# A change to a kernel

A Trainium2 kernel in Tile for eight cores. Each change is traced through the code before it is run; then its result is given, and at the end why.

## The reference

~~~python
import math
import jax, jax.numpy as jnp
from jax import lax
import numpy as np
D_MODEL = 1024
BATCH = 1
SEQ = 512
DEPTH = 1
CHUNK = 64
Q_BLOCK = 128
FOX_HEADS = 8
FOX_HEAD_DIM = 64
FOX_WIDTH = FOX_HEADS * FOX_HEAD_DIM
DIFF_HEADS = 4
DIFF_HALF_DIM = 64
DIFF_HEAD_DIM = 2 * DIFF_HALF_DIM
DIFF_WIDTH = DIFF_HEADS * DIFF_HEAD_DIM
MIX_WIDTH = FOX_WIDTH + DIFF_WIDTH
IN_COLS = 3 * FOX_WIDTH + FOX_HEADS + 3 * DIFF_WIDTH
PEER_HEADS = 8
PEER_N_KEYS = 128
PEER_N_EXPERTS = PEER_N_KEYS * PEER_N_KEYS
PEER_HALF_DIM = 128
PEER_QUERY_DIM = 2 * PEER_HALF_DIM
PEER_TOPK = 16
PEER_TOKEN_BLOCK = 128
RMS_EPS = 1e-6
kernel_name = "hybrid_fox_diffattn_peer_block"
def _rmsnorm(x, g):
    xf = x.astype(jnp.float32)
    y = xf * lax.rsqrt(jnp.mean(xf * xf, axis=-1, keepdims=True) + RMS_EPS)
    return (y * g.astype(jnp.float32)).astype(x.dtype)
def _alibi_slopes(n):
    return jnp.asarray([2.0 ** (-8.0 * (i + 1) / n) for i in range(n)], dtype=jnp.float32)
def _sweep(body, n_blocks):
    out = lax.map(body, jnp.arange(n_blocks))
    nb, b, h, qb, dv = out.shape
    return out.transpose(1, 0, 3, 2, 4).reshape(b, nb * qb, h * dv)
def _forgetting_attention(q, k, v, log_f):
    seq = q.shape[2]
    scale = FOX_HEAD_DIM ** -0.5
    c = jnp.cumsum(log_f, axis=-1)
    key_pos = jnp.arange(seq)
    def body(i):
        start = i * Q_BLOCK
        qb = lax.dynamic_slice_in_dim(q, start, Q_BLOCK, axis=2)
        cq = lax.dynamic_slice_in_dim(c, start, Q_BLOCK, axis=2)
        t = start + jnp.arange(Q_BLOCK)
        logits = (jnp.einsum('bhqd,bhkd->bhqk', qb, k).astype(jnp.float32) * scale
                  + (cq[..., :, None] - c[..., None, :]))
        mask = key_pos[None, :] <= t[:, None]
        p = jax.nn.softmax(jnp.where(mask, logits, -jnp.inf), axis=-1)
        return jnp.einsum('bhqk,bhkd->bhqd', p.astype(v.dtype), v)
    return _sweep(body, seq // Q_BLOCK)
def _differential_attention(q1, k1, q2, k2, v, lam, lambda_init, subln_g):
    seq = q1.shape[2]
    scale = DIFF_HALF_DIM ** -0.5
    slopes = _alibi_slopes(DIFF_HEADS)
    key_pos = jnp.arange(seq)
    def body(i):
        start = i * Q_BLOCK
        q1b = lax.dynamic_slice_in_dim(q1, start, Q_BLOCK, axis=2)
        q2b = lax.dynamic_slice_in_dim(q2, start, Q_BLOCK, axis=2)
        t = start + jnp.arange(Q_BLOCK)
        dist = jnp.abs(t[:, None] - key_pos[None, :]).astype(jnp.float32)
        alibi = -slopes[:, None, None] * dist[None]
        mask = (key_pos[None, :] // CHUNK) <= (t[:, None] // CHUNK)
        l1 = jnp.einsum('bhqd,bhkd->bhqk', q1b, k1).astype(jnp.float32) * scale + alibi
        l2 = jnp.einsum('bhqd,bhkd->bhqk', q2b, k2).astype(jnp.float32) * scale + alibi
        a1 = jax.nn.softmax(jnp.where(mask, l1, -jnp.inf), axis=-1)
        a2 = jax.nn.softmax(jnp.where(mask, l2, -jnp.inf), axis=-1)
        attn = a1 - lam * a2
        o = jnp.einsum('bhqk,bhkd->bhqd', attn.astype(v.dtype), v)
        return _rmsnorm(o, subln_g) * (1.0 - lambda_init)
    return _sweep(body, seq // Q_BLOCK)
def _peer(xn, w_q, sub_keys, u_tab, v_tab):
    b, s, d = xn.shape
    blocks = xn.reshape(-1, PEER_TOKEN_BLOCK, d)
    def body(xb):
        q = (xb @ w_q).reshape(PEER_TOKEN_BLOCK, PEER_HEADS, 2, PEER_HALF_DIM)
        sc = jnp.einsum('thpd,hpkd->thpk', q, sub_keys).astype(jnp.float32)
        s1, i1 = lax.top_k(sc[:, :, 0], PEER_TOPK)
        s2, i2 = lax.top_k(sc[:, :, 1], PEER_TOPK)
        cand = (s1[..., :, None] + s2[..., None, :]).reshape(PEER_TOKEN_BLOCK, PEER_HEADS, -1)
        cidx = (i1[..., :, None] * PEER_N_KEYS + i2[..., None, :]).reshape(PEER_TOKEN_BLOCK, PEER_HEADS, -1)
        top_s, pos = lax.top_k(cand, PEER_TOPK)
        eidx = jnp.take_along_axis(cidx, pos, axis=-1)
        g = jax.nn.softmax(top_s, axis=-1).astype(xb.dtype)
        u_sel = jnp.take(u_tab, eidx, axis=0)
        hid = jax.nn.gelu(jnp.einsum('thkd,td->thk', u_sel, xb), approximate=False) * g
        v_sel = jnp.take(v_tab, eidx, axis=0)
        return jnp.einsum('thk,thkd->td', hid, v_sel)
    return lax.map(body, blocks).reshape(b, s, d)
def setup_float32(seed: int = 0) -> dict:
    key = jax.random.key(0)
    ks = jax.random.split(key, 17)
    f32 = jnp.float32
    n = lambda k, shape, sc: jax.random.normal(k, shape, f32) * sc
    return {
        "x": n(ks[0], (BATCH, SEQ, D_MODEL), 1.0),
        "norm1_g": 1.0 + n(ks[1], (DEPTH, D_MODEL), 0.02),
        "w_in": n(ks[2], (DEPTH, D_MODEL, IN_COLS), D_MODEL ** -0.5),
        "b_f": 2.5 + n(ks[3], (DEPTH, FOX_HEADS), 0.5),
        "lambda_q1": n(ks[4], (DEPTH, DIFF_HALF_DIM), 0.1),
        "lambda_k1": n(ks[5], (DEPTH, DIFF_HALF_DIM), 0.1),
        "lambda_q2": n(ks[6], (DEPTH, DIFF_HALF_DIM), 0.1),
        "lambda_k2": n(ks[7], (DEPTH, DIFF_HALF_DIM), 0.1),
        "subln_g": 1.0 + n(ks[8], (DEPTH, DIFF_HEAD_DIM), 0.02),
        "w_out": n(ks[9], (DEPTH, MIX_WIDTH, D_MODEL), MIX_WIDTH ** -0.5),
        "norm2_g": 1.0 + n(ks[10], (DEPTH, D_MODEL), 0.02),
        "peer_w_q": n(ks[11], (DEPTH, D_MODEL, PEER_HEADS * PEER_QUERY_DIM), D_MODEL ** -0.5),
        "peer_sub_keys": n(ks[12], (DEPTH, PEER_HEADS, 2, PEER_N_KEYS, PEER_HALF_DIM), PEER_HALF_DIM ** -0.5),
        "peer_u": n(ks[13], (DEPTH, PEER_N_EXPERTS, D_MODEL), D_MODEL ** -0.5),
        "peer_v": n(ks[14], (DEPTH, PEER_N_EXPERTS, D_MODEL), 0.5),
        "final_g": 1.0 + n(ks[15], (D_MODEL,), 0.02),
    }
def reference_float32(x, norm1_g, w_in, b_f, lambda_q1, lambda_k1, lambda_q2, lambda_k2,
              subln_g, w_out, norm2_g, peer_w_q, peer_sub_keys, peer_u, peer_v, final_g):
    b, s, _ = x.shape
    split_pts = np.cumsum([FOX_WIDTH, FOX_WIDTH, FOX_WIDTH, FOX_HEADS, DIFF_WIDTH, DIFF_WIDTH])
    h = x
    for layer in range(DEPTH):
        xn = _rmsnorm(h, norm1_g[layer])
        proj = xn @ w_in[layer]
        qa, ka, va, fa, qb, kb, vb = jnp.split(proj, split_pts, axis=-1)
        heads_a = lambda t: t.reshape(b, s, FOX_HEADS, FOX_HEAD_DIM).transpose(0, 2, 1, 3)
        log_f = jax.nn.log_sigmoid((fa + b_f[layer]).astype(jnp.float32)).transpose(0, 2, 1)
        out_a = _forgetting_attention(heads_a(qa), heads_a(ka), heads_a(va), log_f)
        heads_b = lambda t: t.reshape(b, s, DIFF_HEADS, DIFF_HEAD_DIM).transpose(0, 2, 1, 3)
        qb_h, kb_h, vb_h = heads_b(qb), heads_b(kb), heads_b(vb)
        lambda_init = 0.8 - 0.6 * math.exp(-0.3 * layer)
        lam = (jnp.exp(jnp.sum(lambda_q1[layer].astype(jnp.float32) * lambda_k1[layer].astype(jnp.float32)))
               - jnp.exp(jnp.sum(lambda_q2[layer].astype(jnp.float32) * lambda_k2[layer].astype(jnp.float32)))
               + lambda_init)
        out_b = _differential_attention(
            qb_h[..., :DIFF_HALF_DIM], kb_h[..., :DIFF_HALF_DIM],
            qb_h[..., DIFF_HALF_DIM:], kb_h[..., DIFF_HALF_DIM:],
            vb_h, lam, lambda_init, subln_g[layer])
        mixed = jnp.concatenate([out_a, out_b], axis=-1)
        h = h + mixed @ w_out[layer]
        hn = _rmsnorm(h, norm2_g[layer])
        h = h + _peer(hn, peer_w_q[layer], peer_sub_keys[layer], peer_u[layer], peer_v[layer])
    return _rmsnorm(h, final_g)
_drawn_inputs = setup_float32
def setup_float32(seed=0):
    import zlib
    import numpy as np
    out = dict(_drawn_inputs(seed))
    spreads = {}
    factors = {}
    for name, (base, spread) in spreads.items():
        noise = np.random.default_rng([zlib.crc32(name.encode()), seed]).standard_normal(out[name].shape)
        drawn = base * np.exp(spread * noise) if base else spread * noise
        out[name] = __import__('jax').numpy.asarray(drawn.astype(out[name].dtype))
    for name, factor in factors.items():
        out[name] = (out[name] * factor).astype(out[name].dtype)
    return out
def setup_inputs():
    return {k: jnp.asarray(v).astype(jnp.bfloat16) for k, v in setup_float32(0).items()}
def reference(**inputs):
    out = reference_float32(**{k: v.astype(jnp.float32) for k, v in inputs.items()})
    return jax.tree.map(lambda v: v.astype(jnp.bfloat16), out)
~~~

## The kernel

This version passes the check below.

~~~python
from concourse import mybir
import concourse.bass as bass
import ml_dtypes
from contextlib import ExitStack
import numpy as np
ALU = mybir.AluOpType
AF = mybir.ActivationFunctionType
BF = mybir.dt.bfloat16
F32 = mybir.dt.float32
U32 = mybir.dt.uint32
F16 = mybir.dt.float16
EPS = 1e-6
BIG = 3e38
NEG = -1e30
ALL = [list(range(8))]
RECTS = ((0, 1, 16), (1, 2, 8), (2, 4, 5), (4, 8, 3), (8, 16, 1))
NCAND = sum((b - a) * n for a, b, n in RECTS)
def input_shard_spec():
    s = ("core_a", "core_b", "hbm")
    return {
        "b_f": (None, s),
        "w_out": (None, None, s),
        "norm2_g": (None, s),
        "peer_w_q": (None, None, s),
        "peer_sub_keys": (None, s, None, None, None),
        "peer_u": (None, s, None),
        "peer_v": (None, s, None),
    }
def _consts():
    bf = ml_dtypes.bfloat16
    t = np.arange(128)
    tri = np.where(t[None, :] >= t[:, None], -8.0, 0.0).astype(np.float32)
    neg = np.where(np.arange(128)[None, :] > np.arange(128)[:, None], NEG, 0.0).astype(bf)
    u = np.arange(128) % 16
    s = np.arange(128) // 16
    sel = np.zeros((128, 8, 128), np.float32)
    for k in range(8):
        for p in range(128):
            sel[p, k, 16 * k + p % 16] = 1.0
    exp8 = (s[None, :] == np.arange(8)[:, None]).astype(bf)
    dbias = np.zeros((8, 128, 768), np.float32)
    for r in range(8):
        head, par = r // 2, r % 2
        slope = 2.0 ** (-2 * (head + 1))
        for tile, off, n in ((par, 0, 256), (3 - par, 256, 512)):
            q = tile * 128 + np.arange(128)[:, None]
            k = np.arange(n)[None, :]
            b = -8.0 * slope * np.abs(q - k)
            dbias[r, :, off:off + n] = np.where(k // 64 <= q // 64, b, NEG)
    m2 = (u[:, None] == u[None, :]).astype(np.float32) / 1024.0
    cb = np.zeros((128, 384), bf)
    cb[:, 0:128] = np.eye(128)
    cb[:, 128:256] = neg
    cb[0:8, 256:384] = exp8
    return dict(cb=cb, tri=tri, m2=m2, sel=sel.astype(bf), dbias=dbias)
def kernel(tc, ins, outs):
    with tc.manual_schedule():
        _kernel(tc, ins, outs)
def _kernel(tc, ins, outs):
    nc = tc.nc
    V, S, T, P = nc.vector, nc.scalar, nc.tensor, nc.gpsimd
    dram = {k: nc.inline_tensor(v, name="c_" + k) for k, v in _consts().items()}
    X = mybir.AxisListType.X
    stack = ExitStack()
    block = {}
    def open_exchanges(dsts):
        stack.close()
        block["cc"] = stack.enter_context(tc.collective(replica_groups=ALL, shared_outs=dsts, sems=len(dsts)))
        block["n"] = 0
    def exchange(dst, src, pat, rearrange=False, **kw):
        cc = block["cc"]
        sem = cc.sems[block["n"]]
        block["n"] += 1
        kw["rearrange" if rearrange else "repeat"] = pat
        inc = cc.remote_dma_broadcast_einops(dst, src, remote_sem=sem, **kw)
        cc.wait_inc(sem, inc, acquire=[dst])
    AG = "R p f -> S p R f"
    with tc.sbuf_pool(name="sb", bufs=1) as sb, tc.psum_pool(name="ps", bufs=1) as ps:
        cnt = [0]
        def bank(tag="a", bufs=4, shape=(128, 512), dt=F32):
            cnt[0] += 1
            return ps.tile(list(shape), dt, name=f"ps{cnt[0]}", tag=tag, bufs=bufs)
        def f2(name, shape=(128, 512), dt=F32):
            cnt[0] += 1
            return sb.tile(list(shape), dt, name=f"{name}_{cnt[0]}", tag="f2", bufs=8)
        def big(name, shape=(128, 8, 512)):
            return sb.tile(list(shape), BF, name=name, tag="t8", bufs=4)
        def small(name, n, dt=F32, bufs=4):
            cnt[0] += 1
            return sb.tile([128, n], dt, name=f"{name}_{cnt[0]}", tag=name, bufs=bufs)
        xT = big("xT")
        cb = sb.tile([128, 384], BF, name="cb")
        S.dma_start(cb[:], dram["cb"][:, :])
        S.dma_start(xT[:], ins["x"][0], transpose=True)
        S.preload_act_table_set("natural_log_exp_and_others")
        rows = sb.tile([8, 128], BF, name="rows")
        P.dma_start(rows[:], ins["norm1_g"][0].rearrange("(k p) -> k p", p=128))
        pid = nc.sync.partition_id()
        warm = sb.tile([128, 512], BF, name="warm")
        V.memset(warm[:], 0.0)
        ones = sb.tile([128, 128], BF, name="ones")
        V.memset(ones[:], 1.0)
        mean1024 = sb.tile([128, 128], BF, name="mean1024")
        V.memset(mean1024[:], 1.0 / 1024)
        mean128 = sb.tile([128, 128], BF, name="mean128")
        V.memset(mean128[:], 1.0 / 128)
        warm_bank = ["g", 2]
        def keep_warm(n):
            junk = bank(*warm_bank)
            for _ in range(n):
                T.matmul(junk[:], lhsT=ones[:], rhs=warm[:], start=True, stop=True)
        pt_ = T.partition_id()
        sp0 = (pt_ % 2) * 128
        sp1 = 384 - (pt_ % 2) * 128
        keep_warm(4)
        ident, neg, exp8 = cb[:, 0:128], cb[:, 128:256], cb[0:8, 256:384]
        bfc = sb.tile([128, 1], BF, name="bfc")
        P.dma_start(bfc[:], ins["b_f"][0:1, :].to_broadcast([128, 1]))
        lamr = sb.tile([128, 4, 64], BF, name="lamr")
        for i, k in enumerate(("lambda_q1", "lambda_k1", "lambda_q2", "lambda_k2")):
            P.dma_start(lamr[:, i, :], ins[k][0:1, :].to_broadcast([128, 64]))
        rows2 = sb.tile([2, 128], BF, name="rows2")
        P.dma_start(rows2[0:1, :], ins["norm2_g"][0:1, :])
        P.dma_start(rows2[1:2, :], ins["subln_g"][0:1, :])
        fg8 = sb.tile([8, 128], BF, name="fg8")
        P.dma_start(fg8[:], ins["final_g"].rearrange("(k p) -> k p", p=128))
        W = sb.tile([128, 8, 577], BF, name="W", tag="w9", bufs=2)
        w = ins["w_in"][0]
        tri = sb.tile([128, 128], F32, name="tri")
        dmask = sb.tile([128, 768], F32, name="dmask", tag="eq", bufs=1)
        def load_w(*parts):
            for o, src, n in parts:
                nc.sync.dma_start(W[:, :, o:o + n], w[:, bass.ds(src, n)].rearrange("(k p) c -> p k c", p=128))
        load_w((576, pid + 1536, 1), (0, pid * 64, 64), (64, pid * 64 + 512, 64), (256, (pid // 2) * 128 + 2056, 128))
        nc.sync.dma_start(tri[:], dram["tri"][:, :])
        load_w((128, (pid // 2) * 128 + 1544, 128), (384, pid * 64 + 1024, 64), (448, (pid // 2) * 128 + 2568, 128))
        nc.sync.dma_start(dmask[:], dram["dbias"][bass.ds(pid, 1)].rearrange("a p f -> (a p) f"))
        skT = sb.tile([128, 256], BF, name="skT")
        nc.sync.dma_start(skT[:], ins["peer_sub_keys"][0, 0].rearrange("a k c -> (a k) c"), transpose=True)
        UT = [sb.tile([128, 8, 512], BF, name=f"UT{r}", tag="uv", bufs=5) for r in range(4)]
        def load_u(r, a=0, b=512):
            nc.sync.dma_start(UT[r][:, :, a:b], ins["peer_u"][0][r * 512 + a:r * 512 + b, :], transpose=True)
        load_u(0)
        load_u(1, 0, 256)
        wof = sb.tile([128, 8, 128], BF, name="wof")
        for t in range(2):
            nc.sync.dma_start(wof[t * 64:(t + 1) * 64], ins["w_out"][0][0:512, :].rearrange("(h p) c -> p h c", p=64))
        wod = sb.tile([128, 4, 128], BF, name="wod")
        nc.sync.dma_start(wod[:], ins["w_out"][0][512:1024, :].rearrange("(h p) c -> p h c", p=128))
        wq = sb.tile([128, 8, 256], BF, name="wq")
        def load_wq():
            V.memset(wq[:, :, 0:1], 0.0)
            nc.sync.dma_start(wq[:], ins["peer_w_q"][0].rearrange("(k p) c -> p k c", p=128))
        sel = sb.tile([128, 8, 128], BF, name="sel")
        m2 = sb.tile([128, 128], F32, name="m2")
        Vt = [sb.tile([128, 4, 1024], BF, name=f"Vt{r}", tag="uv", bufs=5) for r in range(4)]
        def load_v(r, tiles=range(4)):
            if r < 3:
                V.memset(Vt[r][:, tiles[0], 0:1], 0.0)
            for j in tiles:
                i = r * 4 + j
                nc.sync.dma_start(Vt[r][:, j, :], ins["peer_v"][0][i * 128:(i + 1) * 128, :])
            if r == 1:
                nc.sync.dma_start(sel[:], dram["sel"][:, :, :])
                nc.sync.dma_start(m2[:], dram["m2"][:, :])
        onef = sb.tile([128, 128], F32, name="onef")
        V.memset(onef[:], 1.0)
        vv = sb.tile([128, 4, 256], BF, name="vv")
        V.memset(vv[:, :, 0:64], 1.0)
        epst = sb.tile([128, 1], F32, name="epst")
        V.memset(epst[:], EPS)
        pv = V.partition_id()
        def rstd_of(out, mean_square):
            S.activation(out, mean_square, AF.Ln, bias=epst[0:out.shape[0], :])
            S.activation(out, out, AF.Exp, scale=-0.5)
        pt = bank("s", 2)
        T.matmul(pt[:, 0:8], lhsT=rows[:], rhs=ident[0:8, 0:8], start=True, stop=True)
        keep_warm(13)
        gcol = sb.tile([128, 10], F32, name="gcol")
        V.tensor_copy(gcol[:, 0:8], pt[:, 0:8])
        sq = big("sq")
        rbp = bank("s", 2)
        rb = f2("rb")
        xg = big("xg")
        def gain(k):
            V.tensor_scalar(xg[:, k, :], xT[:, k, :], gcol[:, k:k + 1], None, ALU.mult)
        def square(k, eng):
            if eng is S:
                S.activation(sq[:, k, :], xT[:, k, :], AF.Square)
            else:
                eng.tensor_tensor(sq[:, k, :], xT[:, k, :], xT[:, k, :], ALU.mult)
        for k in range(8):
            gain(k)
        for k in (6, 7):
            square(k, P)
        for k in range(8):
            if k < 4:
                square(k, S)
            elif k < 6:
                square(k, V)
        iotj = sb.tile([128, 128, 16], BF, name="iotj")
        P.iota(iotj[:], [[1, 128], [0, 16]], base=0, channel_multiplier=0, allow_small_or_imprecise_dtypes=True)
        iotc = sb.tile([128, NCAND, 16], BF, name="iotc")
        P.iota(iotc[:], [[1, NCAND], [0, 16]], base=0, channel_multiplier=0, allow_small_or_imprecise_dtypes=True)
        identf = sb.tile([128, 128], F32, name="identf")
        V.tensor_copy(identf[:], ident)
        ident16 = sb.tile([128, 128], F16, name="ident16")
        V.tensor_copy(ident16[:], ident)
        pqk = bank()
        pf = bank("g", 2)
        T.matmul(pf[:, 0:12], lhsT=ones[:], rhs=warm[:, 0:12], start=True, stop=False, skip_group_check=True)
        def forget(ks):
            for k in ks:
                for tt in range(4):
                    T.matmul(pf[:, tt:tt + 1], lhsT=xg[:, k, tt * 128:(tt + 1) * 128], rhs=W[:, k, 576:577], start=False,
                             stop=(k == 7), skip_group_check=True)
        def qk(ks):
            for k in ks:
                T.matmul(pqk[:], lhsT=W[:, k, 0:128], rhs=xg[:, k, :], start=(k == 0), stop=(k == 7))
        def sums(ks):
            for k in ks:
                for tt in range(4):
                    T.matmul(pf[:, 8 + tt:9 + tt], lhsT=sq[:, k, tt * 128:(tt + 1) * 128], rhs=mean1024[:, 0:1], start=False,
                             stop=(k == 5), skip_group_check=True)
        forget((0, 1))
        sums((0,))
        forget((2, 3))
        sums((1,))
        forget((4, 5))
        sums((6, 2))
        forget((6, 7))
        qk(range(1))
        sums((3, 7, 4, 5))
        rc = sb.tile([128, 4], F32, name="rc")
        rstd_of(rc[:], pf[:, 8:12])
        scratch = sb.tile([128, 2304], F32, name="scratch", tag="w9", bufs=2)
        gate, cpr = scratch[:, 0:512], scratch[:, 512:1024]
        zf = sb.tile([128, 4], F32, name="zf")
        V.tensor_tensor(zf[:], pf[:, 0:4], rc[:], ALU.mult)
        V.tensor_scalar(zf[:], zf[:], bfc[:, 0:1], None, ALU.add)
        az = sb.tile([128, 4], F32, name="az")
        V.scalar_tensor_tensor(az[:], zf[:], -1.0, zf[:], ALU.mult, ALU.max)
        S.activation(az[:], az[:], AF.Exp, scale=-1.0)
        S.activation(az[:], az[:], AF.Ln, bias=1.0)
        dgr = scratch[:, 1280:1792].rearrange("p (a f) -> p a f", a=4)
        dgh = dgr.bitcast(BF).rearrange("p a (c f) -> p a c f", c=2)
        for t in range(4):
            V.tensor_scalar(dgh[:, t, 0, :], identf[:], rc[:, t:t + 1], None, ALU.mult)
        for t in range(4):
            V.scalar_tensor_tensor(dgh[:, t, 1, :], identf[:], rc[:, t:t + 1], dgh[:, t, 0, :], ALU.mult, ALU.subtract)
        def project_in(p, o, ks=range(8)):
            for k in ks:
                T.matmul(p[:], lhsT=W[:, k, o:o + 128], rhs=xg[:, k, :], start=(k == 0), stop=(k == 7))
        qk(range(1, 8))
        pdk, pdq = bank(), bank()
        project_in(pdk, 256, range(4))
        for t in range(4):
            for c in range(2):
                T.matmul(rbp[:, t * 128:(t + 1) * 128], lhsT=ones[:], rhs=dgh[:, t, c, :], start=(c == 0), stop=(c == 1))
        S.activation(rb[:], rbp[:], AF.Copy)
        project_in(pdk, 256, range(4, 8))
        qT = sb.tile([64, 512], BF, name="qT")
        kT = sb.tile([64, 512], BF, name="kT")
        sgcol = sb.tile([128, 1], F32, name="sgcol")
        lamt = sb.tile([128, 1], F32, name="lamt")
        lam = lamt[:, 0:1]
        lj = scratch[:, 1024:1152].rearrange("p (a b) -> p a b", a=2)
        l2 = sb.tile([128, 2], F32, name="l2")
        for i in range(2):
            P.tensor_tensor(lj[:, i, :], lamr[:, 2 * i, :], lamr[:, 2 * i + 1, :], ALU.mult)
        V.tensor_reduce(l2[:], lj, X, ALU.add)
        for t, o in enumerate((sp0, sp1)):
            for k in range(8):
                T.matmul(pdq[:, t * 128:(t + 1) * 128], lhsT=W[:, k, 128:256], rhs=xg[:, k, bass.ds(o, 128)], start=(k == 0), stop=(k == 7))
        pt2 = bank("g", 2)
        T.matmul(pt2[:, 0:2], lhsT=rows2[:], rhs=ident[0:2, 0:2], start=True, stop=True)
        lf = sb.tile([128, 8], F32, name="lf")
        V.scalar_tensor_tensor(lf[:, 0:4], zf[:], 0.0, az[:], ALU.min, ALU.subtract)
        V.tensor_scalar(lf[:, 5:6], lf[:, 0:1], -8.0, None, ALU.mult)
        for i in (1, 2):
            V.scalar_tensor_tensor(lf[:, 5 + i:6 + i], lf[:, i:i + 1], -8.0, lf[:, 4 + i:5 + i], ALU.mult, ALU.add)
        for tt in range(4):
            sl = slice(tt * 128, (tt + 1) * 128)
            if tt % 2:
                S.activation(cpr[:, sl], tri[:], AF.Identity, scale=lf[:, tt:tt + 1], bias=lf[:, 4 + tt:5 + tt])
            else:
                V.tensor_scalar(cpr[:, sl], tri[:], lf[:, tt:tt + 1], lf[:, 4 + tt:5 + tt] if tt else 0.0, ALU.mult, ALU.add)
        V.tensor_tensor(qT[:], pqk[0:64, :], rb[0:64, :], ALU.mult)
        V.tensor_tensor(kT[:], pqk[64:128, :], rb[64:128, :], ALU.mult)
        kd = sb.tile([128, 512], BF, name="kd")
        V.tensor_tensor(kd[:], pdk[:], rb[:], ALU.mult)
        qd = sb.tile([128, 2, 128], BF, name="qd")
        sl0 = (pv % 2) * 128
        sl1 = 384 - (pv % 2) * 128
        V.tensor_tensor(qd[:, 0, :], pdq[:, 0:128], rb[:, bass.ds(sl0, 128)], ALU.mult)
        V.tensor_tensor(qd[:, 1, :], pdq[:, 128:256], rb[:, bass.ds(sl1, 128)], ALU.mult)
        V.tensor_copy(gcol[:, 8:10], pt2[:, 0:2])
        V.tensor_scalar(sgcol[:], gcol[:, 9:10], 1.0 - 0.2, None, ALU.mult)
        S.activation(l2[:], l2[:], AF.Exp)
        nb2 = {"a": 4, "s": 2, "g": 2}
        fsp, fes, dsp, dps, dfs, dgs_, tps, pvs = {}, {}, {}, {}, {}, {}, {}, {}
        pT0 = sb.tile([128, 3, 128], BF, name="pT0", tag="Gs", bufs=2)
        pT1 = sb.tile([128, 4, 2, 128], BF, name="pT1", tag="Gs", bufs=2)
        def val(tt, tag):
            pvs[tt] = bank(tag, nb2[tag])
            for k in range(8):
                T.matmul(pvs[tt][:, 0:192], lhsT=xg[:, k, tt * 128:(tt + 1) * 128], rhs=W[:, k, 384:576], start=(k == 0), stop=(k == 7))
        def val_out(tt):
            S.activation(vv[:, tt, 64:256], pvs[tt][:, 0:192], AF.Copy, scale=rc[:, tt:tt + 1])
        def fox_scores(tt, tag):
            n = (tt + 1) * 128
            fsp[tt] = sp = bank(tag, nb2[tag])
            T.matmul(sp[:, 0:n], lhsT=qT[:, tt * 128:n], rhs=kT[:, 0:n], start=True, stop=False, skip_group_check=True)
            T.matmul(sp[:, tt * 128:n], lhsT=ident, rhs=neg, start=False, stop=True, skip_group_check=True)
        def diff_scores(s_, n, tag):
            for c in range(2):
                dsp[s_, c] = bank(tag, nb2[tag])
                T.matmul(dsp[s_, c][:, 0:n], lhsT=qd[c * 64:(c + 1) * 64, s_, :], rhs=kd[c * 64:(c + 1) * 64, 0:n], start=True, stop=True)
        def fox_max(tt):
            n = (tt + 1) * 128
            e = f2(f"ef{tt}")
            st = small("st", 4, bufs=8)
            V.tensor_tensor_reduce(out=e[:, 0:n], in0=fsp[tt][:, 0:n], in1=gate[:, 0:n], scale=-0.125, scalar=BIG, op0=ALU.add, op1=ALU.min,
                                   accum_out=st[:, 0:1])
            fes[tt] = e, st
        def fox_exp(tt):
            n = (tt + 1) * 128
            e, st = fes[tt]
            fes[tt] = pb = small("pb", 512, BF, 4)
            S.activation(pb[:, 0:n], e[:, 0:n], AF.Exp, scale=-1.0, bias=st[:, 0:1])
        def diff_max(s_, c, n, off):
            e = f2(f"ed{s_}{c}")
            st = small("st", 4, bufs=8)
            V.tensor_tensor_reduce(out=e[:, 0:n], in0=dsp[s_, c][:, 0:n], in1=dmask[:, off:off + n], scale=-0.125, scalar=BIG,
                                   op0=ALU.add, op1=ALU.min, accum_out=st[:, 0:1])
            dfs[s_, c] = e, st
        def diff_exp(s_, c, n):
            e, st = dfs[s_, c]
            dps[s_, c] = p = f2(f"pd{s_}{c}", (128, 512), F16)
            S.activation(p[:, 0:n], e[:, 0:n], AF.Exp, scale=-1.0, bias=st[:, 0:1], accum_out=st[:, 1:2])
        def diff_scale(s_):
            for c in range(2):
                st = dfs[s_, c][1]
                V.reciprocal(st[:, 2:3], st[:, 1:2])
                dgs_[s_, c] = d = small("dg16", 128, F16, 4)
                if c:
                    V.tensor_tensor(st[:, 2:3], st[:, 2:3], lam, ALU.mult)
                V.tensor_scalar(d[:], ident16[:], st[:, 2:3], None, ALU.mult)
        def fox_transpose(tt, tp, o):
            for kb in range(tt + 1):
                T.transpose(tp[:, o + kb, :], fes[tt][:, kb * 128:(kb + 1) * 128], ident)
        exs = [sb.tile([128, 256], BF, name=f"exs{h}") for h in range(2)]
        exg = [sb.tile([128, 8, 256], BF, name=f"exg{h}", tag="Gr", bufs=4) for h in range(2)]
        ops, pds, ods, rsds, osqs = {}, {}, {}, {}, {}
        def fox_av(h, tag):
            ops[h] = op = bank(tag, nb2[tag])
            if h == 0:
                T.matmul(op[:, 0:256], lhsT=vv[:, 0, 0:128], rhs=pT0[:, 0:2, :], start=True, stop=False, skip_group_check=True)
                T.matmul(op[:, 128:256], lhsT=vv[:, 1, 0:128], rhs=pT0[:, 2, :], start=False, stop=True, skip_group_check=True)
            else:
                for kb in range(4):
                    lo = 0 if kb < 3 else 1
                    T.matmul(op[:, lo * 128:256], lhsT=vv[:, kb, 0:128], rhs=pT1[:, kb, lo:2, :], start=(kb == 0), stop=(kb == 3),
                             skip_group_check=True)
        def fox_inv(h):
            op = ops[h]
            oz = sb.tile([128, 256], F32, name=f"oz{h}", tag="oz", bufs=1)
            S.activation(oz[64:128, 0:256], op[0:64, 0:256], AF.Ln)
            S.activation(oz[64:128, 0:256], oz[64:128, 0:256], AF.Exp, scale=-1.0)
            ops[h] = op, oz
        def fox_norm(h):
            op, oz = ops[h]
            for t in range(2):
                sl = slice(t * 128, (t + 1) * 128)
                V.tensor_tensor(exs[h][t * 64:(t + 1) * 64, 0:128], op[64:128, sl], oz[64:128, sl], ALU.mult)
        def diff_transpose(s_, n, tag):
            tps[s_] = tp = bank(tag, nb2[tag], (128, 4, 128))
            for kb in range(n // 128):
                for c in range(2):
                    T.matmul(tp[:, kb, :], lhsT=dps[s_, c][:, kb * 128:(kb + 1) * 128], rhs=dgs_[s_, c][:], start=(c == 0), stop=(c == 1))
        def diff_out(s_, n):
            nb = n // 128
            pds[s_] = pd = sb.tile([128, 4, 128], BF, name=f"pd{s_}", tag="pd", bufs=2)
            V.tensor_copy(pd[:, 0:nb, :], tps[s_][:, 0:nb, :])
        def diff_av(s_, n, tag):
            nb = n // 128
            ods[s_] = od = bank(tag, nb2[tag])
            for kb in range(nb):
                T.matmul(od[:, 0:128], lhsT=vv[:, kb, 128:256], rhs=pds[s_][:, kb, :], start=(kb == 0), stop=(kb == nb - 1))
        def diff_square(s_, tag):
            osq = sb.tile([128, 128], BF, name=f"osq{s_}")
            S.activation(osq[:], ods[s_][:, 0:128], AF.Square)
            osqs[s_] = ssp = bank(tag, nb2[tag])
            T.matmul(ssp[:, 0:128], lhsT=mean128[:], rhs=osq[:], start=True, stop=True)
        def diff_rstd(s_):
            rsds[s_] = rsd = sb.tile([128, 128], F32, name=f"rsd{s_}")
            rstd_of(rsd[:], osqs[s_][:, 0:128])
        def diff_norm(s_):
            V.scalar_tensor_tensor(exs[s_][:, 128:256], ods[s_][:, 0:128], sgcol[:, 0:1], rsds[s_][:], ALU.mult, ALU.mult)
        hs, hts = f2("hs"), f2("hts")
        hgx = [sb.tile([128, 260], BF, name=f"hgx{h}") for h in range(2)]
        hgT = big("hgT", (128, 2, 8, 260))
        hnT = big("hnT")
        rs2 = sb.tile([128, 4], F32, name="rs2")
        rc2 = sb.tile([128, 4], F32, name="rc2")
        qhi = sb.tile([128, 2, 2, 256], BF, name="qhi")
        qlo = sb.tile([128, 2, 2, 256], BF, name="qlo")
        def project(h):
            hl = slice(h * 256, (h + 1) * 256)
            hp = [bank(), bank()]
            for r in range(8):
                for t in range(2):
                    T.matmul(hp[t][:, 0:128], lhsT=wof[t * 64:(t + 1) * 64, r, :], rhs=exg[h][t * 64:(t + 1) * 64, r, 0:128],
                             start=(r == 0), stop=False)
            for t in range(2):
                for r in range(8):
                    if (r % 2 if h == 0 else 1 - r % 2) == t:
                        T.matmul(hp[t][:, 0:128], lhsT=wod[:, r // 2, :], rhs=exg[h][:, r, 128:256], start=False, stop=(r >= 6))
                tl = slice(h * 256 + t * 128, h * 256 + (t + 1) * 128)
                V.tensor_tensor(hs[:, tl], hp[t][:, 0:128], xT[:, bass.ds(pv, 1), tl].rearrange("p a f -> p (a f)"), ALU.add)
            V.tensor_scalar(hgx[h][:, 0:256], hs[:, hl], gcol[:, 8:9], None, ALU.mult)
        def project_out(h):
            hl = slice(h * 256, (h + 1) * 256)
            hsq = sb.tile([128, 256], BF, name=f"hsq{h}")
            S.activation(hsq[:], hs[:, hl], AF.Square)
            sp2 = bank("s" if h == 0 else "g", 2)
            for t in range(2):
                T.matmul(sp2[:, t:t + 1], lhsT=hsq[:, t * 128:(t + 1) * 128], rhs=mean1024[:, 0:1], start=True, stop=True)
            V.tensor_copy(hgx[h][:, 256:258], sp2[:, 0:2])
            V.tensor_tensor(hgx[h][:, 258:260], sp2[:, 0:2], hgx[h][:, 256:258], ALU.subtract)
            exchange(hgT[:, h], hgx[h][:], AG)
        def residual(h):
            hl = slice(h * 256, (h + 1) * 256)
            htp = bank("g", 2)
            for t in range(2):
                T.transpose(htp[:, t * 128:(t + 1) * 128], hs[:, h * 256 + t * 128:h * 256 + (t + 1) * 128], identf[:])
            S.activation(hts[:, hl], htp[:, 0:256], AF.Copy)
        rbps, qps = {}, {}
        rbs = f2("rbs")
        def renorm_a(h):
            cl = slice(2 * h, 2 * h + 2)
            V.tensor_reduce(rs2[:, cl], hgT[:, h, :, 256:260].rearrange("p r (a c) -> p c r a", a=2), mybir.AxisListType.XY, ALU.add)
            rstd_of(rs2[:, cl], rs2[:, cl])
            dgs = f2("dgs", (128, 2, 2, 128), BF)
            for t in range(2):
                r = rs2[:, 2 * h + t:2 * h + t + 1]
                V.tensor_scalar(dgs[:, t, 0, :], identf[:], r, None, ALU.mult)
                V.scalar_tensor_tensor(dgs[:, t, 1, :], identf[:], r, dgs[:, t, 0, :], ALU.mult, ALU.subtract)
            rbps[h] = dgs
        def queries(h):
            qps[h] = qp = bank("a", 4, (128, 2, 256))
            for p in range(2):
                for k in range(8):
                    T.matmul(qp[:, p, :], lhsT=wq[:, k, p * 128:(p + 1) * 128], rhs=hgT[:, h, k, 0:256], start=(k == 0), stop=(k == 7))
        def rows_out(h):
            hl = slice(h * 256, (h + 1) * 256)
            dgs = rbps[h]
            rbp2 = bank("g", 2)
            for t in range(2):
                for c in range(2):
                    T.matmul(rbp2[:, t * 128:(t + 1) * 128], lhsT=ones[:], rhs=dgs[:, t, c, :], start=(c == 0), stop=(c == 1))
            S.activation(rbs[:, hl], rbp2[:, 0:256], AF.Copy)
            hn = sb.tile([128, 256], BF, name=f"hn{h}")
            V.scalar_tensor_tensor(hn[:], hs[:, hl], gcol[:, 8:9], rbp2[:, 0:256], ALU.mult, ALU.mult)
            exchange(hnT[:, :, hl], hn[:], AG)
        def queries_out(h):
            S.activation(qhi[:, h], qps[h][:], AF.Copy)
            V.tensor_tensor(qlo[:, h], qps[h][:], qhi[:, h], ALU.subtract)
        scs = []
        def scores(pair):
            sc = bank("s", 2, (128, 2, 2, 128))
            scs.append(sc)
            for h in range(2):
                sl = slice(h * 128, (h + 1) * 128)
                for p in range(2):
                    T.matmul(sc[:, h, p, :], lhsT=qhi[:, pair, p, sl], rhs=skT[:, p * 128:(p + 1) * 128], start=True, stop=False)
                    T.matmul(sc[:, h, p, :], lhsT=qlo[:, pair, p, sl], rhs=skT[:, p * 128:(p + 1) * 128], start=False, stop=True)
        st_ = [dict() for _ in range(4)]
        def route_a(qq):
            d = st_[qq]
            sc = scs[qq // 2][:, qq % 2]
            m = sb.tile([128, 2, 16], F32, name=f"m{qq}", tag="m", bufs=2)
            ix = sb.tile([128, 2, 16], U32, name=f"ix{qq}", tag="ix", bufs=2)
            tmp = sb.tile([128, 2, 128], F32, name=f"tm{qq}", tag="tm", bufs=2)
            for p in range(2):
                V.max(m[:, p, 0:8], sc[:, p, :])
            for p in range(2):
                V.match_replace(tmp[:, p, :], m[:, p, 0:8], sc[:, p, :], -BIG)
            for p in range(2):
                V.max_index(ix[:, p, 0:8], m[:, p, 0:8], sc[:, p, :])
            yield
            for p in range(2):
                V.max(m[:, p, 8:16], tmp[:, p, :])
            for p in range(2):
                V.max_index(ix[:, p, 8:16], m[:, p, 8:16], tmp[:, p, :])
            ca = small("ca", NCAND, bufs=2)
            ce = small("ce", NCAND, bufs=2)
            cd = sb.tile([128, 2, 16], F32, name=f"cd{qq}", tag="cd", bufs=2)
            def rects(eng, dst, src):
                o = 0
                for a, b, n in RECTS:
                    eng.tensor_tensor(dst[:, o:o + (b - a) * n].rearrange("p (a n) -> p a n", n=n),
                                      src[:, 0, a:b].unsqueeze(2).to_broadcast([128, b - a, n]),
                                      src[:, 1, 0:n].unsqueeze(1).to_broadcast([128, b - a, n]), ALU.add)
                    o += (b - a) * n
            rects(V, ca, m)
            yield
            tv = small("tv", 16, bufs=2)
            ti = small("ti", 16, U32, 2)
            ca2 = small("ca2", NCAND, bufs=2)
            V.max(tv[:, 0:8], ca[:])
            V.match_replace(ca2[:], tv[:, 0:8], ca[:], -BIG)
            V.max_index(ti[:, 0:8], tv[:, 0:8], ca[:])
            V.max(tv[:, 8:16], ca2[:])
            dd = sb.tile([128, 4, 16], F32, name=f"d{qq}", tag="d", bufs=2)
            V.max_index(ti[:, 8:16], tv[:, 8:16], ca2[:])
            yield
            V.tensor_scalar(cd[:, 0, :], ix[:, 0, :], 128.0, None, ALU.mult)
            V.tensor_copy(cd[:, 1, :], ix[:, 1, :])
            rects(P, ce, cd)
            V.tensor_scalar(dd[:, 0, :], tv[:], tv[:, 0:1], None, ALU.subtract)
            S.activation(dd[:, 1, :], dd[:, 0, :], AF.Tanh, scale=rc2[:, qq:qq + 1])
            tf = small("tf", 16, BF, 2)
            V.tensor_copy(tf[:], ti[:])
            eq = sb.tile([128, NCAND, 16], BF, name=f"eq{qq}", tag="eqb", bufs=1)
            V.tensor_tensor(eq[:], iotc[:], tf[:].unsqueeze(1).to_broadcast([128, NCAND, 16]), ALU.is_equal)
            ep = sb.tile([128, NCAND, 16], F32, name=f"ep{qq}", tag="eq", bufs=1)
            P.tensor_tensor(ep[:], eq[:], ce[:].unsqueeze(2).to_broadcast([128, NCAND, 16]), ALU.mult)
            z = small("z", 2, bufs=2)
            pk = sb.tile([128, 3, 16], BF, name=f"pk{qq}", tag="pk", bufs=2)
            V.tensor_scalar(dd[:, 2, :], dd[:, 1, :], -1.0, 1.0, ALU.mult, ALU.add)
            V.reciprocal(dd[:, 2, :], dd[:, 2, :])
            V.scalar_tensor_tensor(dd[:, 3, :], dd[:, 1, :], 1.0, dd[:, 2, :], ALU.add, ALU.mult, accum_out=z[:, 0:1])
            V.reciprocal(z[:, 1:2], z[:, 0:1])
            V.tensor_scalar(pk[:, 2, :], dd[:, 3, :], z[:, 1:2], None, ALU.mult)
            d.update(ep=ep, pk=pk)
        routes = [route_a(q) for q in range(4)]
        def finish_routes(qq):
            for _ in routes[qq]:
                pass
        def route_b(qq):
            ep, pk = st_[qq]["ep"], st_[qq]["pk"]
            code = small("co", 16, U32, 2)
            with nc.allow_low_precision(reason="one nonzero integer below 2**14 per row"):
                V.tensor_reduce(code[:], ep[:].rearrange("p c k -> p k c"), X, ALU.add)
            ij = sb.tile([128, 2, 16], U32, name=f"ij{qq}", tag="ij", bufs=2)
            V.tensor_scalar(ij[:, 0, :], code[:], 7, None, ALU.logical_shift_right)
            V.tensor_scalar(ij[:, 1, :], code[:], 127, None, ALU.bitwise_and)
            V.tensor_copy(pk[:, 0:2, :], ij[:])
        hid = [big("hid0"), big("hid1")]
        def hidden(i):
            hh = bank()
            for k in range(8):
                T.matmul(hh[:], lhsT=UT[i // 4][:, k, (i % 4) * 128:(i % 4 + 1) * 128], rhs=hnT[:, k, :], start=(k == 0), stop=(k == 7))
            S.activation(hid[i // 8][:, i % 8, :], hh[:], AF.Gelu)
        NRAW = 3
        raw = {}
        def hidden_raw(i, h):
            if h == 0:
                raw[i] = bank()
            for k in range(8):
                T.matmul(raw[i][:, h * 256:(h + 1) * 256], lhsT=UT[i // 4][:, k, (i % 4) * 128:(i % 4 + 1) * 128], rhs=hgT[:, h, k, 0:256],
                         start=(k == 0), stop=(k == 7))
        def hidden_out(i):
            t = f2("hr")
            V.tensor_tensor(t[:], raw[i][:], rbs[:], ALU.mult)
            S.activation(hid[i // 8][:, i % 8, :], t[:], AF.Gelu)
        cp = bank("s", 2)
        T.matmul(cp[:], lhsT=onef[:], rhs=cpr, start=True, stop=True)
        S.activation(gate, cp[:], AF.Copy)
        diff_scores(0, 256, "g")
        diff_max(0, 0, 256, 0)
        diff_exp(0, 0, 256)
        diff_max(0, 1, 256, 0)
        diff_exp(0, 1, 256)
        fox_scores(0, "a")
        fox_scores(1, "a")
        fox_max(0)
        fox_exp(0)
        fox_max(1)
        fox_exp(1)
        diff_scores(1, 512, "a")
        val(0, "s")
        val(1, "s")
        V.scalar_tensor_tensor(lam, l2[:, 1:2], -(0.8 - 0.6), l2[:, 0:1], ALU.add, ALU.subtract)
        diff_scale(0)
        diff_max(1, 0, 512, 256)
        val_out(0)
        val_out(1)
        diff_exp(1, 0, 512)
        tp0 = bank("a", 4, (128, 4, 128), BF)
        diff_transpose(0, 256, "a")
        fox_transpose(0, tp0, 0)
        fox_transpose(1, tp0, 1)
        fox_scores(2, "a")
        fox_scores(3, "s")
        V.tensor_copy(pT0[:], tp0[:, 0:3, :])
        diff_out(0, 256)
        diff_av(0, 256, "g")
        fox_av(0, "g")
        diff_max(1, 1, 512, 256)
        fox_max(2)
        diff_square(0, "s")
        fox_inv(0)
        diff_rstd(0)
        val(2, "a")
        val(3, "a")
        keep_warm(1)
        fox_max(3)
        fox_norm(0)
        diff_norm(0)
        diff_exp(1, 1, 512)
        open_exchanges([exg[0][:], exg[1][:], hgT[:, 0], hgT[:, 1], hnT[:, :, 0:256], hnT[:, :, 256:512]])
        exchange(exg[0][:], exs[0][:], AG)
        fox_exp(2)
        diff_scale(1)
        fox_exp(3)
        val_out(2)
        val_out(3)
        diff_transpose(1, 512, "a")
        tp2 = bank("a", 4, (128, 4, 128), BF)
        fox_transpose(2, tp2, 0)
        tp3 = bank("s", 2, (128, 4, 128), BF)
        fox_transpose(3, tp3, 0)
        keep_warm(1)
        diff_out(1, 512)
        S.activation(pT1[:, 0:3, 0, :], tp2[:, 0:3, :], AF.Copy)
        V.tensor_copy(pT1[:, :, 1, :], tp3[:])
        load_wq()
        project(0)
        diff_av(1, 512, "g")
        fox_av(1, "g")
        diff_square(1, "s")
        project_out(0)
        fox_inv(1)
        diff_rstd(1)
        fox_norm(1)
        diff_norm(1)
        exchange(exg[1][:], exs[1][:], AG)
        residual(0)
        keep_warm(2)
        renorm_a(0)
        V.tensor_scalar(rc2[:, 0:2], rs2[:, 0:2], 0.5, None, ALU.mult)
        queries(0)
        project(1)
        queries_out(0)
        hidden_raw(0, 0)
        rows_out(0)
        project_out(1)
        load_v(0, range(2))
        hidden_raw(1, 0)
        residual(1)
        scores(0)
        hidden_raw(2, 0)
        renorm_a(1)
        next(routes[0])
        queries(1)
        rows_out(1)
        V.tensor_scalar(rc2[:, 2:4], rs2[:, 2:4], 0.5, None, ALU.mult)
        queries_out(1)
        next(routes[0])
        hidden_raw(0, 1)
        hidden_raw(1, 1)
        hidden_raw(2, 1)
        scores(1)
        S.preload_act_table_set("gelu_and_others")
        for i in range(NRAW):
            hidden_out(i)
        load_u(1, 256, 512)
        load_u(2)
        load_u(3)
        def send_routes(qq):
            tp = bank("s" if qq == 3 else "g", 2, (128, 4, 128), BF)
            T.transpose(tp[0:48, 0, :], st_[qq]["pk"][:].rearrange("p a b -> p (a b)"), ident)
            pkT = sb.tile([48, 128], BF, name=f"pkT{qq}", tag="pkT", bufs=2)
            S.activation(pkT[:], tp[0:48, 0, :], AF.Copy)
            own = owns[qq]
            exchange(own[:].rearrange("p a b -> p (a b)"), pkT[:], "R (w k) (S u) -> S (R k) (w u)", True, sizes=dict(u=16, k=16))
            st_[qq]["own"] = own
        def onehots(qq):
            own = st_[qq]["own"]
            def bc(i):
                return own[:, i, :].unsqueeze(1).to_broadcast([128, 128, 16])
            AB = sb.tile([128, 2, 128, 16], BF, name=f"AB{qq}", tag="w9", bufs=2)
            A, B = AB[:, 0], AB[:, 1]
            V.tensor_tensor(A, iotj[:], bc(0), ALU.is_equal)
            V.tensor_tensor(B, iotj[:], bc(1), ALU.is_equal)
            V.tensor_tensor(A, A, bc(2), ALU.mult)
            st_[qq]["AB"] = (A, B)
        def gates(qq, cs):
            A, B = st_[qq]["AB"]
            if 0 in cs:
                st_[qq]["Gs"] = sb.tile([128, 128, 16], BF, name=f"Gs{qq}", tag="Gs", bufs=2)
            Gs = st_[qq]["Gs"]
            for c in cs:
                gp = bank(*(("a", 4) if c % 2 else ("g", 2)), (128, 4, 128))
                for u in range(4):
                    T.matmul(gp[:, u, :], lhsT=B[:, :, c * 4 + u], rhs=A[:, :, c * 4 + u], start=True, stop=True)
                S.activation(Gs[:, :, c * 4:(c + 1) * 4], gp[:].rearrange("p u i -> p i u"), AF.Copy)
            if 3 in cs:
                Gr = Grs[qq]
                exchange(Gr[:], Gs[:].rearrange("p (c i) u -> p c (i u)", c=8), "R p S f -> S p R f", True)
                st_[qq]["Gr"] = Gr
        def gate_hidden(qq, z):
            gv = st_[qq]["Gr"][:].rearrange("p R (i u) -> p i R u", u=16)
            hv = hid[z][:, :, qq * 128:(qq + 1) * 128].rearrange("p i (R u) -> p i R u", R=8)
            V.tensor_tensor(hv, hv, gv[:, z * 8:(z + 1) * 8], ALU.mult)
        def outputs(qq, half, between=None):
            sl = slice(qq * 128, (qq + 1) * 128)
            if half == 0:
                st_[qq]["os"] = f2("os", (128, 1024), BF)
                st_[qq]["rv"] = rvs[qq]
            osb, rv = st_[qq]["os"], st_[qq]["rv"]
            lo = half * 512
            for n in ((256, 128, 128) if qq == 3 and half == 1 else (512,)):
                hl = slice(lo, lo + n)
                ov = bank()
                for i in range(16):
                    if between and i == 3:
                        between()
                    T.matmul(ov[:, 0:n], lhsT=hid[i // 8][:, i % 8, sl], rhs=Vt[i // 4][:, i % 4, hl], start=(i == 0), stop=(i == 15))
                S.activation(osb[:, hl], ov[:, 0:n], AF.Copy)
                if qq == 3:
                    exchange(rv[:, hl], osb[:, hl], "R (S u) d -> S (R u) d", True, sizes=dict(u=16))
                lo += n
            if qq < 3 and half == 1:
                exchange(rv[:].rearrange("p (r d) -> p r d", r=8), osb[:], "R (S u) (s d) -> S (s u) R d", True, sizes=dict(u=16, s=8))
        def finish_a(qq):
            rv = st_[qq]["rv"]
            s2 = small("s2", 2, bufs=2)
            jk = small("jk", 128, BF, 2)
            h2 = small("h2", 128, bufs=2)
            if qq < 3:
                V.tensor_reduce(h2[:], rv[:].rearrange("p (r d) -> p d r", r=8), X, ALU.add)
                V.tensor_tensor(h2[:], h2[:], hown[:, qq, :], ALU.add)
                V.tensor_tensor_reduce(out=jk[:], in0=h2[:], in1=h2[:], scale=1.0, scalar=0.0, op0=ALU.mult, op1=ALU.add, accum_out=s2[:, 0:1])
            else:
                pr = bank("s", 2)
                T.matmul(pr[:, 0:128], lhsT=identf[:], rhs=hown[:, qq, :], start=True, stop=False)
                for s in range(8):
                    if s == 4:
                        finish_b(2)
                    T.matmul(pr[:, 0:128], lhsT=sel[:, s, :], rhs=rv[:, s * 128:(s + 1) * 128], start=False, stop=(s == 7))
                S.activation(jk[:], pr[:, 0:128], AF.Square, accum_out=s2[:, 0:1])
                V.tensor_tensor(h2[:], pr[:, 0:128], fgs[:], ALU.mult)
            st_[qq].update(h2=h2, s2=s2)
        def finish_b(qq):
            sl = slice(qq * 128, (qq + 1) * 128)
            h2, s2 = st_[qq]["h2"], st_[qq]["s2"]
            pm = bank("g" if qq == 3 else "s", 2)
            T.matmul(pm[:, 0:1], lhsT=m2[:], rhs=s2[:, 0:1], start=True, stop=True)
            rstd_of(s2[:, 1:2], pm[:, 0:1])
            y = small("y", 128, BF, 2)
            if qq == 3:
                S.activation(y[:], h2[:], AF.Copy, scale=s2[:, 1:2])
            else:
                V.scalar_tensor_tensor(y[:], h2[:], s2[:, 1:2], fgs[:], ALU.mult, ALU.mult)
            yg = ygs[qq]
            exchange(yg[:], y[:], "R (s u) d -> S (R u) (s d)", sizes=dict(u=16))
            nc.sync.dma_start(outs[0][0][sl, :], yg[:])
        fgp = bank("g", 2)
        T.matmul(fgp[:, 0:128], lhsT=exp8, rhs=fg8[:], start=True, stop=True)
        fgs = sb.tile([128, 128], F32, name="fgs")
        S.activation(fgs[:], fgp[:, 0:128], AF.Copy)
        hown = sb.tile([128, 4, 128], F32, name="hown")
        owns = [sb.tile([128, 3, 16], BF, name=f"own{q}") for q in range(4)]
        Grs = [sb.tile([128, 8, 256], BF, name=f"Gr{q}", tag="Gr", bufs=4) for q in range(4)]
        rvs = [sb.tile([128, 1024], BF, name=f"rv{q}") for q in range(4)]
        ygs = [sb.tile([128, 1024], BF, name=f"yg{q}") for q in range(4)]
        flat = "p a b -> p (a b)"
        def hid_range(a, b):
            for i in range(a, b):
                hidden(i)
        finish_routes(0)
        next(routes[1])
        hid_range(NRAW, 5)
        route_b(0)
        hid_range(5, 6)
        finish_routes(1)
        open_exchanges([hown[:].rearrange(flat), owns[0][:].rearrange(flat), owns[1][:].rearrange(flat), Grs[0][:],
                        owns[2][:].rearrange(flat), Grs[1][:], owns[3][:].rearrange(flat), rvs[0][:], Grs[2][:], rvs[1][:], Grs[3][:],
                        ygs[0][:], rvs[2][:], ygs[1][:], rvs[3][:, 0:512], rvs[3][:, 512:768], ygs[2][:], rvs[3][:, 768:896], rvs[3][:, 896:1024],
                        ygs[3][:]])
        exchange(hown[:].rearrange("p a b -> p (a b)"), hts[:], "R (S u) f -> S (R u) f", True, sizes=dict(u=16))
        send_routes(0)
        next(routes[2])
        hid_range(6, 9)
        route_b(1)
        load_v(0, range(2, 4))
        load_v(1)
        send_routes(1)
        onehots(0)
        load_v(2)
        hid_range(9, 11)
        next(routes[2])
        gates(0, (0, 1))
        finish_routes(2)
        hid_range(11, 12)
        load_v(3)
        gates(0, (2, 3))
        route_b(2)
        onehots(1)
        next(routes[3])
        hid_range(12, 14)
        send_routes(2)
        hid_range(14, 15)
        gates(1, (0, 1))
        hid_range(15, 16)
        gates(1, (2, 3))
        gate_hidden(0, 0)
        onehots(2)
        gate_hidden(0, 1)
        next(routes[3])
        outputs(0, 0)
        gates(2, (0, 1))
        for z in range(2):
            gate_hidden(1, z)
        finish_routes(3)
        S.preload_act_table_set("natural_log_exp_and_others")
        route_b(3)
        outputs(0, 1)
        gates(2, (2, 3))
        outputs(1, 0, lambda: send_routes(3))
        onehots(3)
        for z in range(2):
            gate_hidden(2, z)
        finish_a(0)
        outputs(1, 1)
        gates(3, (0, 1))
        gates(3, (2, 3))
        outputs(2, 0, lambda: finish_b(0))
        for z in range(2):
            gate_hidden(3, z)
        outputs(2, 1)
        finish_a(1)
        outputs(3, 0)
        finish_b(1)
        finish_a(2)
        outputs(3, 1)
        finish_a(3)
        finish_b(3)
        stack.close()
~~~

## The check

Each version is built for the chip and then run in the instruction-level simulator with its race detector on. The run must end, and the outputs must be finite and agree with the reference within bounds. A version can fail by a data race, a semaphore race, a deadlock, NaN or inf, wrong values, a read of memory that it has not written, or a refusal by the build. The simulator fills memory that was never written with NaN and refuses most reads of bytes that still belong to an earlier tile. Tile gives a tile its slot at its first write; tiles of one tag take their slots in the order in which the code first writes them, while other ready work may be reordered; a deadlock over slots is found when the kernel is built. The race detector takes semaphore waits and drains, with what follows from them, as order. Queue order serves between TensorE's matmuls and transposes, except in the row-tile case below; on another engine it does not order a compute instruction's write after an earlier compute instruction's read, whatever the distance. It also counts as data races, when nothing orders them, two engines on one PSUM bank and 32-partition quadrant, reads included; two matmuls from different row tiles of one tiling mode into one bank and quadrant; and two Pool instructions in which different Q7 cores both read or both write the same 16 partitions, the cores being counted from each operand's start partition. A wait on an engine's compute instruction covers its earlier compute instructions. Most reads of SBUF or PSUM bytes last written under another tensor's name are refused, padding included.

## Change 1, to the kernel above

~~~diff
--- before.py
+++ after.py
@@ -422,12 +422,12 @@
         def project_out(h):
             hl = slice(h * 256, (h + 1) * 256)
             hsq = sb.tile([128, 256], BF, name=f"hsq{h}")
-            S.activation(hsq[:], hs[:, hl], AF.Square)
             sp2 = bank("s" if h == 0 else "g", 2)
             for t in range(2):
-                T.matmul(sp2[:, t:t + 1], lhsT=hsq[:, t * 128:(t + 1) * 128], rhs=mean1024[:, 0:1], start=True, stop=True)
-            V.tensor_copy(hgx[h][:, 256:258], sp2[:, 0:2])
-            V.tensor_tensor(hgx[h][:, 258:260], sp2[:, 0:2], hgx[h][:, 256:258], ALU.subtract)
+                tl = slice(t * 128, (t + 1) * 128)
+                S.activation(hsq[:, tl], hs[:, h * 256 + t * 128:h * 256 + (t + 1) * 128], AF.Square)
+                T.matmul(sp2[:, t:t + 1], lhsT=hsq[:, tl], rhs=mean1024[:, 0:1], start=True, stop=True)
+            V.tensor_copy(hgx[h][:, 256:260].bitcast(F32), sp2[:, 0:2])
             exchange(hgT[:, h], hgx[h][:], AG)
         def residual(h):
             hl = slice(h * 256, (h + 1) * 256)
@@ -439,7 +439,7 @@
         rbs = f2("rbs")
         def renorm_a(h):
             cl = slice(2 * h, 2 * h + 2)
-            V.tensor_reduce(rs2[:, cl], hgT[:, h, :, 256:260].rearrange("p r (a c) -> p c r a", a=2), mybir.AxisListType.XY, ALU.add)
+            V.tensor_reduce(rs2[:, cl], hgT[:, h, :, 256:260].bitcast(F32).rearrange("p r c -> p c r"), X, ALU.add)
             rstd_of(rs2[:, cl], rs2[:, cl])
             dgs = f2("dgs", (128, 2, 2, 128), BF)
             for t in range(2):
@@ -615,6 +615,7 @@
         fox_exp(2)
         diff_scale(1)
         fox_exp(3)
+        load_wq()
         val_out(2)
         val_out(3)
         diff_transpose(1, 512, "a")
@@ -626,12 +627,11 @@
         diff_out(1, 512)
         S.activation(pT1[:, 0:3, 0, :], tp2[:, 0:3, :], AF.Copy)
         V.tensor_copy(pT1[:, :, 1, :], tp3[:])
-        load_wq()
         project(0)
         diff_av(1, 512, "g")
         fox_av(1, "g")
+        project_out(0)
         diff_square(1, "s")
-        project_out(0)
         fox_inv(1)
         diff_rstd(1)
         fox_norm(1)
@@ -643,10 +643,10 @@
         V.tensor_scalar(rc2[:, 0:2], rs2[:, 0:2], 0.5, None, ALU.mult)
         queries(0)
         project(1)
+        hidden_raw(0, 0)
+        project_out(1)
         queries_out(0)
-        hidden_raw(0, 0)
         rows_out(0)
-        project_out(1)
         load_v(0, range(2))
         hidden_raw(1, 0)
         residual(1)
~~~

### Trace

1. Hunks in order.
 - `project_out`: Square splits into two 128-column halves, each followed by its matmul into `sp2`. The hi/lo pair in `hgx[h][:, 256:260]` becomes one F32 copy through a bitcast.
 - `renorm_a`: reads `hgT[:, h, :, 256:260]` as F32, reducing over X.
 - `load_wq()` moves above `val_out(2)`.
 - `project_out(0)` moves before `diff_square(1, "s")`, so tag "s" changes order.
 - `hidden_raw(0, 0)` and `project_out(1)` move before `queries_out(0)`/`rows_out(0)`; tags "a" and "g" and the exchange numbering change.

2. Split Square. For h=1, t=1, input is `hs[:, 384:512]` and output `hsq[:, 128:256]`; t=0 takes 256:384 and 0:128. Together they cover the same columns. Each matmul reads only its half, after ScalarE writes it. Both matmuls have `start=True`. The PSUM page says this clears bits, not data, over the bank, so column 0 survives column 1's start. VectorE reads `sp2[:, 0:2]` after both, and ScalarE touches only SBUF here, so no engine pair meets in the bank.

3. F32 view of `hgx`. Columns 256:260 are bytes 512..519 of a 520-byte row: two aligned floats. The copy is F32 PSUM to F32 SBUF, legal on VectorE. All eight bytes are written before `exchange(hgT[:, h], hgx[h][:], AG)`, and columns 0:256 come from `project`. The exchange carries BF on both sides, so there is no cast and bytes move unchanged.

4. Receiving view. `hgT` is (128, 2, 8, 260). At h=1 the element offset is 2080+256=2336, even; strides 260 become 130 and 4160 become 2080 floats. The view is [128, 8, 2], rearranged to p c r, reduced over r=8 to [128, 2], matching `rs2[:, cl]`. Previously XY added r and the hi/lo pair; now the exact float is added, which agrees to rounding. Does any reader still treat 256:260 as BF? `queries` and `hidden_raw` stop at `0:256`, so none does.

5. Could the low halves be NaN as BF? The low 16 bits of a float can have all eight exponent bits set, and over thousands of values some probably do. Only the DMA sees them as BF; arithmetic sees F32. Whether the check examines DMA payloads for NaN is not in the printed lines. This stays a residual risk.

6. `load_wq` earlier. It does `V.memset(wq[:, :, 0:1], 0.0)` and then the sync DMA over all of `wq`. `wq` has its own tag and its first reader is `queries(0)`, still later. The memset neither waits on anything new nor feeds the exchange.

7. Tag "s", two slots: `fox_scores(3)`, ssp0, tp3, now sp2(0), then ssp1. sp2 needs one of the earlier tiles free: fox_scores(3) is read by `fox_max(3)` and ssp0 by `diff_rstd(0)`, both earlier. ssp1 then needs tp3 free, and `V.tensor_copy(pT1[:, :, 1, :], tp3[:])` precedes. `scores(0)` comes after sp2's copy. No cycle.

8. Does the ScalarE stall deadlock? `project_out(0)` now waits on `project(0)`, hence on exchange 0, ahead of `diff_square(1)`. Every core issued exchange 0 before that point, and nothing behind the stall feeds it. `project_out(1)` likewise needs only exg[1], sent by every core earlier.

9. Tag "a", four slots: `queries(0)` qp, two hp from `project(1)`, raw0 make four. The next is raw1 in `hidden_raw(1, 0)`, after `queries_out(0)` reads qp and `project(1)` reads hp. Later raw2 and queries(1) take freed slots. It fits.

10. Tag "g", two slots: htp0, keep_warm junk, sp2(1), rbp2(0), htp1. htp0 is freed by the `hts` copy, junk has no reader, and sp2(1) is freed by its tensor_copy before htp1. It closes.

11. Exchange numbering: exg0, hgT0, exg1, hgT1, hnT0, hnT1. `block["n"]` still gives each its own semaphore out of six, in one order on all cores, and `inc` is waited on that same semaphore. No two transfers share one, so the swap makes no ambiguous wait.

12. Weighing: slots, orders and semaphores close. The riskiest access is the F32 bitcast across the BF exchange, closed by `V.tensor_copy(hgx[h][:, 256:260].bitcast(F32), sp2[:, 0:2])` with the matching view in `renorm_a`; a finiteness check on BF payloads or a restriction on strided bitcasts is the remaining doubt. Forecast: it passes.

Verdict before the run: it passes the check (chance of passing: 75 in 100).

### Result

The version produced NaN or inf.

~~~text
concourse.bass_interp.WorkerFailure: Worker process crashed during simulation: 3 (exit code 1), 7 (exit code 1)
Worker 3 raised bass_rust.NonfiniteError: hgx0_390 has 1 nan elements, 0.0030048076923076925%
(The other workers' errors are in this exception's `raised`, and on stderr.)
~~~

## Trying a fix

Step 5 names it: `hgx0_390` is `hgx[0]`, whose BF payload has 128 x 260 = 33280 elements, and one NaN is the printed 0.0030048%, on worker 3. While the exchange reads `hgx[h]` as BF, both halves need finite BF values, so here the sender's pair and the receiver's sum return; `hgx[1]` is mended too.

~~~diff
--- before.py
+++ after.py
@@ -428,5 +428,6 @@
                 S.activation(hsq[:, tl], hs[:, h * 256 + t * 128:h * 256 + (t + 1) * 128], AF.Square)
                 T.matmul(sp2[:, t:t + 1], lhsT=hsq[:, tl], rhs=mean1024[:, 0:1], start=True, stop=True)
-            V.tensor_copy(hgx[h][:, 256:260].bitcast(F32), sp2[:, 0:2])
+            V.tensor_copy(hgx[h][:, 256:258], sp2[:, 0:2])
+            V.tensor_tensor(hgx[h][:, 258:260], sp2[:, 0:2], hgx[h][:, 256:258], ALU.subtract)
             exchange(hgT[:, h], hgx[h][:], AG)
         def residual(h):
@@ -440,5 +441,5 @@
         def renorm_a(h):
             cl = slice(2 * h, 2 * h + 2)
-            V.tensor_reduce(rs2[:, cl], hgT[:, h, :, 256:260].bitcast(F32).rearrange("p r c -> p c r"), X, ALU.add)
+            V.tensor_reduce(rs2[:, cl], hgT[:, h, :, 256:260].rearrange("p r (a c) -> p c r a", a=2), mybir.AxisListType.XY, ALU.add)
             rstd_of(rs2[:, cl], rs2[:, cl])
             dgs = f2("dgs", (128, 2, 2, 128), BF)
~~~

Finite mean squares rounded to BF and their finite remainders leave no arbitrary low word in the payload, and the XY sum puts the pair back together. The split Square, the earlier `load_wq()` and the new orders stay. The payload size is unchanged, and VectorE makes both reads of `sp2` after both matmuls. The remaining risk is a fault of the new order that the early stop hid; the slot counts seem to close, so a pass is likely. Chance of passing: 88 in 100.

The patched version passed the check.

The passing run confirms that finite hi/lo values remove the refusal and that the split Square, earlier `load_wq()` and new orders pass together; no hunk was tested alone. It does not show which instruction raised the error, and the patched version was not run on a chip. The patch cures the payload's format. It gives up the change's single F32 copy and exact float, sending a rounded value and its rounded remainder.

## Why change 1 failed

A transfer's payload is judged in the dtype of its access pattern, not in that of the value packed into it. In the failing version `exchange(hgT[:, h], hgx[h][:], AG)` is the only line that reads `hgx`, and its source is bf16, so that read is very likely the one refused. Before the change the pair was two finite bf16 numbers. On a chip the DMA copies the bytes unchanged, so only the checker objects.

The trace in hindsight. Step 5 reached the place and let it go. It said that "some probably do" have all eight exponent bits set and that "Only the DMA sees them as BF", then called the matter "a residual risk" because a check of DMA payloads was not printed. The check does list "NaN or inf" as a failure beside "wrong values", and the exchange reads its source in bf16.

The number was never worked out. A bf16 is NaN in 254 of its 65536 bit patterns. 256 floats in each half on each of eight cores, two halves, make 4096 low halves, so about 16 NaNs are expected in a full run if the low bits are roughly uniform. That is near certainty on such bits, not a doubt to carry into a forecast of 75 in 100.

Step 3's "no cast and bytes move unchanged" is right about the bytes but says nothing of how they are judged. Step 12 then called the access closed by the F32 copy and the matching view in `renorm_a`, which close only the arithmetic, and forecast a pass with the finiteness check left as a doubt. Step 1 also has a slip with no part in the failure: the order of first writes on tag "a" does not change, since `queries(0)`, `project(1)`, `hidden_raw(0, 0)` and `hidden_raw(1, 0)` still follow one another; only `queries_out(0)`, which reads the first of these tiles, comes later. The patched version keeps the orders of steps 6 to 11 and passes.

To carry over. When a change packs raw fp32 bits into a bf16 tile, check the dtype in which every instruction and transfer reads those bytes. Where one reads them as bf16 and the low bits are roughly uniform, multiply the number of low halves by 254/65536 to see whether a finiteness check is likely to meet a NaN.
